# A change to a kernel

A Trainium2 kernel in raw Bass. Each change is traced through the code before it is run; then its result is given, and at the end why.

## The inputs

From the reference program:

~~~python
D_MODEL = 1024
BATCH = 1
SEQ = 512
DEPTH = 1
GRID_W = 64
CTX_LEN = 256
CTX_CHUNK = 64
N_MOD = 6
EPS = 1e-6
HG_HEADS = 8
HG_HEAD_K = 128
HG_HEAD_V = D_MODEL // HG_HEADS
HG_KEY = HG_HEADS * HG_HEAD_K
HG_VAL = HG_HEADS * HG_HEAD_V
GLA_HEADS = 4
GLA_KEY = D_MODEL // 2
GLA_VAL = D_MODEL
GLA_HEAD_K = GLA_KEY // GLA_HEADS
GLA_HEAD_V = GLA_VAL // GLA_HEADS
GLA_GATE_RANK = 16
GLA_GATE_NORMALIZER = 16.0
IN_SIZES = (HG_KEY, HG_KEY, HG_KEY, HG_VAL, HG_VAL,
            GLA_KEY, GLA_KEY, GLA_VAL, GLA_VAL, GLA_GATE_RANK, GLA_GATE_RANK,
            D_MODEL, D_MODEL)
D_IN = 3 * HG_KEY + 2 * HG_VAL + 2 * GLA_KEY + 2 * GLA_VAL + 2 * GLA_GATE_RANK + 2 * D_MODEL
PEER_HEADS = 8
PEER_N_KEYS = 128
PEER_EXPERTS = PEER_N_KEYS * PEER_N_KEYS
PEER_QUERY_DIM = 256
PEER_SUB_DIM = PEER_QUERY_DIM // 2
PEER_TOPK = 16
PEER_BLOCK = 128
DEPTH_2 = 2
N_EVEN = (DEPTH_2 + 1) // 2
N_ODD = DEPTH_2 // 2
NEG = -1e30
TINY = 1e-30
Q_BLOCK = 128
D_FF = 2816
MLA_HEADS = 8
def setup_inputs(seed=0):
    out = dict(first_inputs(seed))
    for name, value in second_inputs(seed + 1).items():
        if name != "x":
            out[name + "_2"] = value
    return out
def setup_inputs(seed=0):
    import zlib
    import numpy as np
    out = dict(_drawn_inputs(seed))
    spreads = {}
    factors = {'c_ctx': 3.71,
     'ada_b': 3.109,
     'hgrn_norm_g': 3.781,
     'gla_gk_w': 2.678,
     'gla_gk_b': 8.0,
     'gla_norm_g': 4.539,
     'norm_ffn_g': 8.0,
     'peer_wq': 3.046,
     'peer_k1': 3.13,
     'peer_k2': 3.118,
     'peer_u': 3.416,
     'peer_v': 3.049,
     'mix_norm_2': 2.823,
     'mla_q_a_norm_2': 8.0,
     'mla_kv_a_norm_2': 5.181,
     'mla_q_norm_2': 8.0,
     'mla_k_norm_2': 8.0,
     'dil_q_norm_2': 8.0,
     'dil_k_norm_2': 8.0,
     'swa_q_norm_2': 8.0,
     'swa_k_norm_2': 8.0,
     'swa_sinks_2': 112.893,
     'nsa_q_norm_2': 8.0,
     'nsa_k_norm_2': 8.0,
     'nsa_cmp_pos_2': 3.631}
    for name, (base, spread) in spreads.items():
        noise = np.random.default_rng([zlib.crc32(name.encode()), seed]).standard_normal(out[name].shape)
        drawn = base * np.exp(spread * noise) if base else spread * noise
        out[name] = jnp.asarray(drawn.astype(out[name].dtype))
    for name, factor in factors.items():
        out[name] = (out[name] * factor).astype(out[name].dtype)
    return out
~~~

## The kernel

This version passes the check below. Parts that the changes do not touch are left out, as marked.

~~~python
from contextlib import ExitStack
import numpy as np
import concourse.bass as bass
from concourse import mybir
ALU = mybir.AluOpType
ACTF = mybir.ActivationFunctionType
F32 = mybir.dt.float32
BF16 = mybir.dt.bfloat16
F32R = mybir.dt.float32r
U32 = mybir.dt.uint32
AX = mybir.AxisListType.X
NEG = -1e30
# ... lines 13 to 23 left out
ARENA = 53100
COLS = {}
_at = 0
for _n, _w in (("c", 16), ("ada_b", 48), ("mix_g", 8), ("lbl", 32), ("hg_g", 1), ("gkb", 8), ("gla_g", 2),
               ("ffn_g", 8), ("fin_g", 8), ("n1", 16), ("nm", 16), ("n2", 16), ("mqa", 2), ("mkva", 1),
               ("mq", 1), ("mk", 1), ("dq", 1), ("dk", 1), ("sq", 1), ("sk", 1), ("nq", 1), ("nk", 3),
               ("pos", 64), ("sink", 8)):
# ... lines 31 to 33 left out
CST = {}
_at = 0
for _n, _w in (("ident", 128), ("bd64", 128), ("ones", 128), ("iota", 128), ("causal", 512), ("cadd", 124),
               ("cmul", 124), ("rot", 96), ("cos", 512), ("sin", 512), ("flip", 128)):
# ... lines 38 to 41 left out
TABLES = (("swa", 8, 0, LT), ("nsa", 8, 8, LT), ("d1", 4, 0, LD1), ("d4", 4, 4, LD4), ("d16", 4, 8, LD4))
# ... lines 43 to 50 left out
    def wait_ge(self, sem, n):
        if n > self.got.get(sem.name, 0):
            self.got[sem.name] = n
            self.e.wait_ge(sem, n)
# ... lines 55 to 62 left out
def build(nc, I, out, scr, y_d, g_d, h_d, stop=None):
    with ExitStack() as ctx:
        def sem(name):
            return ctx.enter_context(nc.semaphore(name))
        arena = ctx.enter_context(nc.sbuf_tensor("arena", [128, ARENA], F32))
        base = nc.sbuf_base - 4 * ARENA
        banks = [ctx.enter_context(nc.psum_tensor(f"bank{i}", [128, 512], F32))[:, :] for i in range(8)]
        top = [0]
        def alloc(n, dt=F32):
            words = n if dt == F32 else (n * {BF16: 2, U32: 4}[dt] + 3) // 4
            a = top[0]
            top[0] += words
            assert top[0] <= ARENA, top[0]
            v = arena[:, a:a + words]
            return v if dt == F32 else v.bitcast(dt)
        n_r = [0]
        def alloc_r(n):
            top[0] += -(top[0] + base // 4) % 8
            a = top[0]
            top[0] += n
            assert top[0] <= ARENA, top[0]
            n_r[0] += 1
            return nc.alloc_sbuf_tensor_at(f"r{n_r[0]}", [128, n], F32R, offset=base + 4 * a)[:, :]
        def tiles(n, w, dt=F32):
            return [alloc(w, dt) for _ in range(n)]
# ... lines 88 to 110 left out
        acc = arena[:, ARENA - S:ARENA]
        hold = top[0]
        ident, bd64, ones, iota = (cst[:, CST[n][0]:CST[n][0] + 128] for n in ("ident", "bd64", "ones", "iota"))
# ... lines 114 to 201 left out
        def dve_normed(dve, q, dst, src, r, gain, tmp, shift=None):
            w = r.shape[1]
            for t in range(KT + 1):
# ... lines 205 to 208 left out
                if t:
                    k = t - 1
                    v = tmp[k % 4][:, 0:w]
                    hi, lo = dst[k]
# ... lines 213 to 218 left out
        def act_normed(act, q, dst, tmp, w, shift=None):
            for k in range(KT):
                act.wait_ge(s_hv, 8 * SCALED[q] + k + 1)
                if shift:
                    act.e.activation(dst[k][0], tmp[k % 4][:, 0:w], ACTF.Identity, bias=shift[k]).then_inc(s_hhi, 1)
                else:
                    act.e.activation(dst[k][0], tmp[k % 4][:, 0:w], ACTF.Copy).then_inc(s_hhi, 1)
# ... lines 226 to 252 left out
        mark = top[0]
        tmp0 = tiles(4, S)
# ... lines 255 to 257 left out
        top[0] = ARENA - 4 * LD1
        tb = tiles(2, LD1)
        ohp = tiles(2, LD1)
# ... lines 261 to 320 left out
        def pe_table(pe, i):
            for j, (t, a, b) in enumerate(chunks):
                if t == i:
                    _, nh, c0, _ = TABLES[i]
                    pe.wait_ge(s_oh[i % 2], 16 * (i // 2 + 1))
                    pe.wait_ge(s_tbc, j - 1)
                    pe.e.matmul(banks[5 + j % 2][0:nh, 0:b - a], relx[0:33, c0:c0 + nh], ohp[i % 2][0:33, a:b], start=True,
# ... lines 328 to 369 left out
        def dve_first(dve):
            dve.e.memset(eps, EPS)
            dve.e.memset(one, 1.0)
            dve.e.memset(relx[32:33, :], NEG)
            dve.wait_ge(s_cst, 32)
            dve.e.tensor_tensor(comb[0:4, :], ident[0:4, 0:2], ident[0:4, 2:4], ALU.add)
            dve.e.tensor_tensor(fg1, col("fin_g", 0, 8), col("n1", 0, 8), ALU.mult)
            for j, (nm, sc) in enumerate((("mq", 96 ** -0.5), ("dq", 0.125), ("sq", 0.125), ("nq", 0.125))):
                t = dve.e.tensor_scalar(gsc[:, j:j + 1], col(nm), sc, None, ALU.mult)
            t.then_inc(s_set, 1)
            dve.wait_ge(s_sil, 2)
            dve.e.tensor_tensor(sil4[:, :, 2:4], sil3, sil4[:, :, 0:2].bitcast(F32), ALU.subtract).then_inc(s_sil, 1)
            dve_low(dve, AHEAD)
            for b in range(5):
                if b < 4:
                    dve_low(dve, 4)
                for j, (t, a, e_) in enumerate(chunks):
                    if t == b:
                        nh = TABLES[b][1]
                        dve.wait_ge(s_tbm, j + 1)
                        dve.wait_ge(s_tab, 16 * (b - 1))
                        dve.e.tensor_copy(tb[b % 2][0:nh, a:e_], banks[5 + j % 2][0:nh, 0:e_ - a]).then_inc(s_tbc, 1)
                if b < 4:
                    dve_mod_add(dve, b, banks[4])
            dve_scaled(dve, 0, 8, "mix_g", 4)
            e0, e1 = lbt[:, 32:48], lbt[:, 48:64]
            l0, l1 = col("lbl", 0, 16), col("lbl", 16, 16)
            dve.e.tensor_tensor(lb, l0, l1, ALU.max).then_inc(s_lb, 1)
            dve.wait_ge(s_lb, 1)
            dve.e.tensor_tensor(e0, l0, lb, ALU.subtract).then_inc(s_lb, 1)
            dve.e.tensor_tensor(e1, l1, lb, ALU.subtract).then_inc(s_lb, 1)
            dve.wait_ge(s_lb, 4)
            dve.e.tensor_tensor(oml, e0, e1, ALU.add).then_inc(s_lb, 1)
            dve.wait_ge(s_lb, 5)
            dve.e.reciprocal(oml, oml).then_inc(s_lb, 1)
            dve.wait_ge(s_lb, 6)
            dve.e.tensor_tensor(lb, e0, oml, ALU.mult).then_inc(s_lb, 1)
            dve.wait_ge(s_lb, 7)
            dve.e.tensor_scalar(oml, lb, -1.0, 1.0, ALU.mult, ALU.add).then_inc(s_lb, 1)
            dve.wait_ge(s_m1, 2)
            dve.wait_ge(s_frms, 2)
            dve_normed(dve, 0, hl, xT, rx, [mod1[:, k, 0:1] for k in range(KT)], tmp0, [modt[:, k, 0:1] for k in range(KT)])
            dve.wait_ge(s_frms, 4)
            dve_normed(dve, 1, hcl, xc, rc, [mod1[:, k, 1:2] for k in range(KT)], tmp0,
                       [modt[:, k, 1:2] for k in range(KT)])
        top[0] = mark
# ... lines 416 to 431 left out
        mx1, mx2 = tiles(2, S), tiles(2, S)
        mx4, mkt = tiles(2, 768), tiles(2, 768)
        msg, mon, myb = [xflat[:, 3584:4096], alloc(S)], tiles(2, S), tiles(2, S)
# ... lines 435 to 437 left out
        cv = [sum(nv[:j]) for j in range(13)]
# ... lines 439 to 487 left out
        for j in range(12):
# ... lines 489 to 501 left out
            for d in range(2):
                in_ring(("s0", j, d), s_s0, 2 * j + d + 1)
                for g, span in enumerate(groups(j)):
                    for e_ in range(2):
                        in_ring(("st", j, d, g, e_), s_stt, 14 * j + 7 * d + span[-1] + 1)
# ... lines 507 to 562 left out
        def pe_core1(pe, j):
            for d in range(2):
                p0, p1 = pe_bank(pe, "kd", j, d, 0), pe_bank(pe, "kd", j, d, 1)
                pe.wait_ge(s_dd, 7 * (2 * j + d) + 6)
                for i in range(6):
                    o = p0[:, i * 128:(i + 1) * 128] if i < 4 else p1[:, (i - 4) * 128:(i - 3) * 128]
                    t = pe.e.transpose(o, mx4[d][:, i * 128:(i + 1) * 128], ident)
# ... lines 570 to 581 left out
        def pe_core2(pe, j):
            dv, v0 = 128 * nv[j], vcol(j)
            pe.wait_ge(s_V, 6 * (max(VAT[a] for a in VAT if a <= j) + 1))
            for d in range(2):
# ... lines 586 to 591 left out
                for g, span in enumerate(groups(j)):
                    two = [pe_bank(pe, "st", j, d, g, e_) for e_ in range(2)]
# ... lines 594 to 616 left out
        def pe_tail(pe, j):
            n = nv[j]
            for v in range(n):
                ps = pe_bank(pe, "y", j, v)
                pe.wait_ge(s_on, cv[j] + n)
                for i in range(4):
                    at = (i % (4 // n)) * 128 * n + 128 * v
                    t = pe.e.transpose(ps[:, 128 * i:128 * i + 128], mon[i * n // 4][:, at:at + 128], ident)
# ... lines 625 to 856 left out
        def dve_core2(dve, j):
            dv = 128 * nv[j]
            for d in range(2):
# ... lines 860 to 862 left out
                for g, span in enumerate(groups(j)):
                    dve.wait_ge(s_stp, n_grp[j] + d * len(groups(j)) + g + 1)
                    for n in span:
# ... lines 866 to 868 left out
                        dve.e.scalar_tensor_tensor(out=Sst[d][:, nxt, 0:dv], in0=Sst[d][:, c, 0:dv],
                                                   scalar=decs[j % 2][:, 8 * d + c:8 * d + c + 1],
                                                   in1=bank("st", j, d, g, c % 2)[:, w:w + dv], op0=ALU.mult,
# ... lines 872 to 925 left out
        top[0] = hold
        yR = [(alloc_r(S), alloc_r(S)) for _ in range(16)]
        ymR = [(alloc_r(S), alloc_r(S)) for _ in range(8)]
        tmp1 = tiles(4, S)
# ... lines 930 to 1024 left out
        top[0] = hold
        H = tiles(4, S)
        keepH = top[0]
# ... lines 1028 to 1032 left out
        keep = top[0]
# ... lines 1034 to 1049 left out
        top[0] = keep
        TC = 64
        stage = [alloc(128 * TC).rearrange("p (n t) -> p n t", n=128) for _ in range(2)]
        AB = [v.rearrange("p (j t n) -> p j t n", j=5, t=TG) for v in tiles(2, 5 * 128 * TG, BF16)]
        top[0] = keepH
        gates = tiles(4, S)
# ... lines 1056 to 1062 left out
        NE = sum(starts)
# ... lines 1064 to 1111 left out
        def pe_peer(pe):
# ... lines 1113 to 1120 left out
            for i in range(4):
# ... lines 1122 to 1129 left out
                for j in range(3):
                    t = pe.e.transpose(banks[j][:, i * 128:(i + 1) * 128], sel[:, j, :], ident)
# ... lines 1132 to 1235 left out
        def dve_select(dve, at):
            dt = [0]
            def step(t):
                dt[0] += 1
                t.then_inc(s_dt, 1)
                return dt[0]
            for i in range(4):
                for b4 in range(4):
# ... lines 1244 to 1246 left out
                    a = [step(dve.e.max(vals[:, n, 0:8], s_)) for n, _, s_ in k4]
                    b = []
                    for (n, r_, s_), a_ in zip(k4, a):
                        dve.wait_ge(s_dt, a_)
                        b.append(step(dve.e.match_replace(r_, vals[:, n, 0:8], s_, -3.0e38)))
                    for n, _, s_ in k4:
                        dve.e.max_index(idx[:, n, 0:8], vals[:, n, 0:8], s_)
                    dve_early(dve, at)
                    a = []
                    for (n, r_, _), b_ in zip(k4, b):
                        dve.wait_ge(s_dt, b_)
                        a.append(step(dve.e.max(vals[:, n, 8:16], r_)))
# ... lines 1259 to 1264 left out
                t = step(dve.e.tensor_copy(idxf, idx))
                for h4 in (range(4), range(4, 8)):
                    a = [step(dve.e.tensor_tensor(cand[:, h, :].rearrange("p (a b) -> p a b", a=16),
# ... lines 1268 to 1271 left out
                    for h, a_ in zip(h4, a):
                        dve.wait_ge(s_dt, a_)
                        b.append(step(dve.e.max(tops[:, h, 0:8], cand[:, h, :])))
                    dve_early(dve, at)
                    a = []
                    for h, b_ in zip(h4, b):
                        dve.wait_ge(s_dt, b_)
                        a.append(step(dve.e.match_replace(eqt[:, h, :], tops[:, h, 0:8], cand[:, h, :], -3.0e38)))
# ... lines 1280 to 1282 left out
                    for h, a_ in zip(h4, a):
                        dve.wait_ge(s_dt, a_)
                        b.append(step(dve.e.max(tops[:, h, 8:16], eqt[:, h, :])))
                    for h, b_ in zip(h4, b):
                        dve.wait_ge(s_dt, b_)
                        a = step(dve.e.max_index(topc[:, h, 8:16], tops[:, h, 8:16], eqt[:, h, :]))
# ... lines 1289 to 1292 left out
                a = step(dve.e.tensor_scalar(tab[:, 1, :], tc1, 15, None, ALU.bitwise_and))
                dve.wait_ge(s_dt, a)
                a = step(dve.e.tensor_copy(tabf, tab))
# ... lines 1296 to 1298 left out
                for half in range(2):
                    dve.wait_ge(s_dt, a)
                    a = step(dve.e.tensor_tensor(eq, tabf[:, half, :].unsqueeze(2).broadcast_to([128, 128, 16]), io16,
# ... lines 1302 to 1305 left out
                    a = step(dve.e.tensor_tensor(eq4, eq4, ix.unsqueeze(2).broadcast_to([128, 8, 16, 16]), ALU.mult))
                    dve_early(dve, at)
                    dve.wait_ge(s_dt, a)
                    a = step(dve.e.tensor_reduce(sel[:, half, :].unsqueeze(2), eq, AX, ALU.add))
# ... lines 1310 to 1314 left out
                a = step(dve.e.tensor_reduce(sm[:, 0:8].unsqueeze(2), sh, AX, ALU.add))
                dve.wait_ge(s_dt, a)
                a = step(dve.e.reciprocal(sm[:, 8:16], sm[:, 0:8]))
# ... lines 1318 to 1322 left out
            a = step(dve.e.tensor_copy(gT, banks[2]))
            for j in range(3):
                dve.wait_ge(s_dt, a)
                t = dve.e.tensor_copy(gs[:, j], gT.unsqueeze(2).broadcast_to([128, S, 2]))
                if j < 2:
                    a = step(t)
                    dve.wait_ge(s_dt, a)
                    a = step(dve.e.tensor_copy(gb, gs[:, j, :, 0]))
                    dve.wait_ge(s_dt, a)
                    a = step(dve.e.tensor_tensor(gT, gT, gb, ALU.subtract))
# ... lines 1333 to 1421 left out
        top[0] = hold
        tmpf = tiles(4, S)
# ... lines 1424 to 1536 left out
        class Norms:
            sq, sm, rms, out = (sem(f"norm_{n}") for n in ("square", "summed", "rms", "normed"))
            def __init__(self, tmp, items, before=None):
                self.tmp, self.items = tmp, items
                self.at = before.end() if before else 0
            def end(self):
                return self.at + len(self.items)
# ... lines 1544 to 1547 left out
            def pe_sum(self, pe, j):
                rows, mat, _, _, _, width, _ = self.items[j]
                pe.wait_ge(self.sq, self.at + j + 1)
                pe.wait_ge(self.rms, 2 * (self.at + j - 1) - 1)
                pe.e.matmul(banks[3 + j % 2][0:rows, 0:width], mat[0:rows, 0:rows], self.tmp[j % 2][0:rows, 0:width],
                            start=True, stop=True).then_inc(self.sm, 1)
            def act_norm(self, act, j):
                rows, _, n, _, _, width, _ = self.items[j]
                r = self.tmp[2 + j % 2][0:rows, 0:width]
                act.wait_ge(self.sm, self.at + j - 1)
                act.e.activation(self.tmp[j % 2][0:rows, 0:width], self.bank(j)[0:rows, 0:width], ACTF.Square).then_inc(self.sq, 1)
                act.wait_ge(self.sm, self.at + j + 1)
                act.wait_ge(self.out, self.at + j - 1)
                act.e.activation(r, banks[3 + j % 2][0:rows, 0:width], ACTF.Ln, scale=1.0 / n,
                                 bias=eps[0:rows, :]).then_inc(self.rms, 1)
                act.wait_ge(self.rms, 2 * (self.at + j) + 1)
                act.e.activation(r, r, ACTF.Exp, scale=-0.5).then_inc(self.rms, 1)
            def dve_norm(self, dve, j):
                rows, _, _, gain, dst, width, view = self.items[j]
                see = view or (lambda v: v)
                dve.wait_ge(self.rms, 2 * (self.at + j) + 2)
                dve.e.scalar_tensor_tensor(out=dst, in0=see(self.bank(j)[0:rows, 0:width]), scalar=gain[0:rows, :],
                                           in1=see(self.tmp[2 + j % 2][0:rows, 0:width]), op0=ALU.mult,
                                           op1=ALU.mult).then_inc(self.out, 1)
        def pe_by_tokens(pe, n_w, n, tok, free):
            free(pe)
            k = 0
            for _ in range(n_w):
                w = stream[n_pe[0]].shape[1]
                hi, lo = pe_weight(pe)
                for j in range(w // n):
                    c = slice(j * n, (j + 1) * n)
                    for i in range(4):
                        t = mm3(pe, banks[i][:, 0:n], [h_[k][:, tok(i)] for h_ in hR], (hi[:, c], lo[:, c]), k == 0,
                                k == KT - 1)
                    k += 1
# ... lines 1584 to 1593 stand in the diff
                    at += len(it["parts"])
                    self.turn_at.append(tt)
                    tt += (len(it["blocks"]) + 3) // 4
                self.part_at.append(at)
                self.turn_at.append(tt)
                self.pairs = []
                for j, it in enumerate(items):
                    if it["to"][0] == len(self.pairs):
                        self.pairs.append([])
                    self.pairs[it["to"][0]].append(j)
# ... lines 1604 to 1612 stand in the diff
                for a in range(n_p):
                    w = 0
                    at = [self.part_at[j + h] + a for h in range(2)]
                    for b in range(len(both[0][a][0])):
                        for h in range(2):
                            l, r, n = both[h][a][0][b]
                            pe.wait_ge(self.mx, at[h] - 2)
                            t = pe.e.matmul(banks[at[h] % 3][:, w:w + n], l, r, start=True, stop=True)
                            if b == len(both[0][a][0]) - 1:
                                t.then_inc(self.sc, 1)
                        w += n
            def pe_second(self, pe, j):
                blocks = self.items[j]["blocks"]
                pe.wait_ge(self.pr, self.at + j + 1)
                for a in range(0, len(blocks), 4):
                    g = self.turn_at[j] + a // 4
# ... lines 1629 to 1635 stand in the diff
                first, last = self.items[j]["ends"]
                pe.wait_ge(self.pt, self.turn_at[j + 2])
                if j == self.pairs[pair][0]:
                    pe.wait_ge(self.pair, self.pair_at + pair - 1)
                n_b = len(self.items[j]["blocks"])
                for b in range(n_b):
                    for h in range(2):
                        _, n, v = self.items[j + h]["blocks"][b]
                        o = banks[6 + pair % 2][64 * h:64 * h + 64, 128 * i:128 * i + 128]
                        t = pe.e.matmul(o, v, self.pts[(j + h) % len(self.pts)][0:n, 128 * b:128 * b + 128],
                                        start=first and b == 0, stop=last and b == n_b - 1)
                        if b == n_b - 1:
                            t.then_inc(self.av, 1)
            def width(self, j):
# ... lines 1650 to 1657 stand in the diff
                    act.e.activation(s_, s_, ACTF.Exp, bias=m[:, 2:3], accum_out=m[:, 3:4])
                    act.e.activation(m[:, 4:5], it["sink"], ACTF.Exp, bias=m[:, 2:3]).then_inc(self.ex, 1)
                else:
                    act.e.activation(s_, s_, ACTF.Exp, bias=m[:, 2:3]).then_inc(self.ex, 1)
            def act_second(self, act, j):
                blocks = self.items[j]["blocks"]
                pt = self.pts[j % len(self.pts)]
                act.wait_ge(self.av, self.at + j - len(self.pts) + 1)
                for a in range(0, len(blocks), 4):
                    g = self.turn_at[j] + a // 4
                    n, m = blocks[a][1], len(blocks[a:a + 4])
                    act.wait_ge(self.tr, g + 1)
                    act.e.activation(pt[0:n, 128 * a:128 * (a + m)], banks[3 + g % 3][0:n, 0:128 * m],
                                     ACTF.Copy).then_inc(self.pt, 1)
            def act_third(self, act, j, dst):
                pair = self.items[j]["to"][0]
# ... lines 1674 to 1695 stand in the diff
                    dve.wait_ge(self.sc, self.part_at[j - j % 2] + 2 * p + j % 2 + 1)
                    dve.e.tensor_tensor_reduce(sb[:, a:a + v], banks[q % 3][:, 0:v], bias, 1.0, NEG * 3, ALU.add, ALU.max,
                                               m[:, p:p + 1]).then_inc(self.mx, 1)
                    a += v
                dve.wait_ge(self.mx, self.part_at[j + 1])
                if len(it["parts"]) == 2:
                    step(dve.e.tensor_tensor(m[:, 0:1], m[:, 0:1], m[:, 1:2], ALU.max))
                    dve.wait_ge(self.st, n[0])
                if it["sink"] is not None:
# ... lines 1705 to 1749 stand in the diff
            hi, lo = sem("o_hi"), sem("o_lo")
            def __init__(self, w, oR, oT, tmp, u, at, gain):
                self.w, self.kts, self.oR, self.oT, self.tmp, self.u, self.gain = w, len(oR), oR, oT, tmp, u, gain
                self.before = at
            def weights(self):
                self.at = [weights([self.w[n]]) for n in range(8)]
            def pe(self, pe):
                u = self.u
                for n in range(8):
                    pe.wait_ge(s_x, 8 * u + n - 3 if n > 3 else 0)
                    pe_proj(pe, 1, self.kts, self.oR, banks[n % 4], lambda k: pe.wait_ge(self.lo, self.before + k + 1))
            def act(self, act):
                for k in range(self.kts):
                    act.e.activation(self.oR[k][0], self.oT[:, k, :], ACTF.Copy).then_inc(self.hi, 1)
                for n in range(8):
                    act_high(act)
                    act_updated(act, self.u, n, self.tmp, self.gain)
            def dve(self, dve):
                for k in range(self.kts):
                    dve.wait_ge(self.hi, self.before + k + 1)
                    dve.e.tensor_tensor(self.oR[k][1], self.oT[:, k, :], self.oR[k][0].bitcast(F32), ALU.subtract).then_inc(self.lo, 1)
                for n in range(8):
                    dve_low(dve)
                    dve.wait_ge(s_used, self.at[n])
                    dve.e.tensor_tensor(xT[:, n, :], banks[n % 4], xT[:, n, :], ALU.add).then_inc(s_x, 1)
                    if n:
                        dve_updated(dve, self.u, n - 1, self.tmp, self.gain)
                dve_updated(dve, self.u, 7, self.tmp, self.gain)
        top[0] = hold
# ... lines 1779 to 1788 stand in the diff
        cos, sin, rot = alloc(512), alloc(512), alloc(96)
        cq = alloc(2 * S).rearrange("p (j t) -> p j t", j=2)
        ckv, kr = alloc(S), alloc(S)
        qTa = alloc(8 * S).rearrange("p (j t) -> p j t", j=8)
        kTa = alloc(8 * S).rearrange("p (j t) -> p j t", j=8)
        Vm = alloc(4 * S).rearrange("p (i n) -> p i n", i=4)
        nb = tiles(2, S)
        top[0] = sc_at
        wqb = alloc(8 * 192).rearrange("p (h n) -> p h n", h=8)
        wkr = alloc(256)
        assert top[0] <= pts_at
        top[0] = pts_at
        wkvb = alloc(1024)
        turned = tiles(2, S)
        nb += tiles(2, S)
        assert top[0] <= pts_at + 4 * 768
        top[0] = mark_a
        T1 = [alloc(4 * 512).rearrange("p (h s) -> p h s", h=4) for _ in range(2)]
        T4 = alloc(4 * 2 * 128).rearrange("p (h j s) -> p h j s", h=4, j=2)
        dq = alloc(6 * S).rearrange("p (j t) -> p j t", j=6)
        dk = alloc(6 * S).rearrange("p (j t) -> p j t", j=6)
        dv_ = alloc(4 * 768).rearrange("p (i n) -> p i n", i=4)
        top[0] = mark_a + 5120
        oRa = [(alloc_r(S), alloc_r(S)) for _ in range(6)]
        s_lda, s_ldT4, s_ldT1 = sem("ld_mla"), sem("ld_T4"), [sem("ld_T1a"), sem("ld_T1b")]
        s_gsq, s_gsm, s_grm, s_gno = (sem(f"rank_{n}") for n in ("square", "summed", "rms", "normed"))
        s_krm, s_krc, s_qk, s_rtm, s_rts, s_vm, s_vmc, s_dv = (sem(n) for n in (
            "kr_product", "kr_copied", "qk_product", "rope_product", "rope_step", "v_product", "v_copied", "dil_v"))
        ab_used = {}
        def residues(v):
            return v.rearrange("p (t b) -> p b t", b=4)[:, :, ::-1]
        def tab_ap(name, offset, pattern):
            return bass.AP(scr.tensor, TAB_AT[name] + offset, pattern)
        na = Norms(ta, [
            (96, ones, 96, gsc[:, 0:1] if j % 2 == 0 else col("mk"), nb[j % 4][0:96, :], S, None) for j in range(16)])
# ... lines 1824 to 1830 stand in the diff
        def dilated(b, h):
            p = 64 * (h % 2)
            q_ = [dq[p:p + 64, (4 * g + h) // 2, slice(3 - b, S, 4)] for g in range(3)]
            k_ = [dk[p:p + 64, (4 * g + h) // 2, :] for g in range(3)]
            return item(
                [([(q_[0], k_[0], 512)], T1[b % 2][:, h, :]),
                 ([(q_[g], k_[g][:, residue(b)], 128) for g in (1, 2)], T4[:, h, :, :].rearrange("p j s -> p (j s)"))],
                [(128 * j, 128, dv_[:, j, 64 * h:64 * h + 64]) for j in range(4)]
                + [(512 + 128 * g, 128, dv_[:, b, 256 + 256 * g + 64 * h:320 + 256 * g + 64 * h]) for g in range(2)],
                (h // 2, h % 2, b))
        att_d = Attention(scores_a, pts_a, small_a, [dilated(b, h) for b in range(4) for h in range(4)], att_a)
        out_a = MixOut(I["abo"], oRa, oTa, ta, 4, 0, gains(*ffn_gain[1]))
        def ab_weights():
            for j in range(15):
                ab_used[j] = weights([I["abT"][j]])
            ab_used["v0"] = weights(split(I["wdv0"]))
            ab_used["v1"] = weights(split(I["wdv1"]))
            out_a.weights()
        def pool_ab(pool):
            pool.wait_ge(s_sqm, 2 * 3 + 2)
            for v, n in ((caus, "causal"), (cos, "cos"), (sin, "sin"), (rot, "rot")):
                pool.e.dma_start(v, I["cst"][:, CST[n][0]:CST[n][0] + CST[n][1]]).then_inc(s_lda, 16)
            pool.e.dma_start(wkr, I["wkr"]).then_inc(s_lda, 16)
            pool.e.dma_start(wkvb, I["wkvb"]).then_inc(s_lda, 16)
            pool.e.dma_start(wqb, I["wqb"].rearrange("h p n -> p h n")).then_inc(s_lda, 16)
            pool.wait_ge(att_a.pair, 4)
            for j, nm in enumerate(("d4", "d16")):
                pool.e.dma_start(T4[:, :, j, :], tab_ap(nm, 0, [[1, 128], [LD4, 4], [1, 128]])).then_inc(s_ldT4, 16)
            for b in range(4):
                if b > 1:
                    pool.wait_ge(att_d.mx, att_d.part_at[4 * (b - 1)])
                for h in range(4):
                    pool.e.dma_start(T1[b % 2][:, h, :],
                                     tab_ap("d1", h * LD1 + 3 - b, [[4, 128], [1, 512]])).then_inc(s_ldT1[b % 2], 16)
        def pe_ab(pe):
# ... lines 1866 to 1880 left out
            for t in range(18):
                if t < 16:
# ... lines 1883 to 1888 left out
                    else:
                        pe.wait_ge(s_krc, 1)
                        pe.e.matmul(o[0:64, :], wkvb[:, 64 * h:64 * h + 64], ckv, start=True, stop=True)
                        pe.e.matmul(o[64:96, :], ident[64:96, 64:96], kr[64:96, :], start=True, stop=True).then_inc(s_qk, 1)
# ... lines 1893 to 1905 left out
            att_a.pe(pe)
            for t in range(13):
                if t < 12:
                    if t == 0:
                        pe.wait_ge(att_a.mx, 32)
# ... lines 1911 to 1917 left out
            att_d.pe(pe)
            out_a.pe(pe)
        def act_ab(act):
# ... lines 1921 to 1946 left out
            att_a.act(act, [reverse(oTa[:, f, :]) for f in range(4)])
# ... lines 1948 to 1956 left out
            att_d.act(act, [residues(oTa[:, 4 + j, :]) for j in range(2)])
            act.wait_ge(att_a.pair, 4)
            act.wait_ge(att_d.pair, 6)
            out_a.act(act)
        def dve_ab(dve):
            dve.wait_ge(s_r, 8)
            dve_normed(dve, 4, hl, xT, ra, gains("nm", 0), ta)
            dve_low(dve, 2)
            dve.wait_ge(s_grm, 2)
            for j in range(2):
                dve.e.scalar_tensor_tensor(out=cq[:, j, :], in0=banks[j], scalar=col("mqa", j), in1=ta[2], op0=ALU.mult,
                                           op1=ALU.mult).then_inc(s_gno, 1)
            dve_low(dve)
            dve.wait_ge(s_grm, 4)
            dve.e.scalar_tensor_tensor(out=ckv, in0=banks[2], scalar=col("mkva"), in1=ra, op0=ALU.mult,
                                       op1=ALU.mult).then_inc(s_gno, 1)
            dve.wait_ge(s_lda, 112)
            for t in range(1, 18):
                if t <= 16:
                    dve.wait_ge(s_rts, 3 * (t - 1) - 9)
                    na.dve_norm(dve, t - 1)
                if t > 1:
                    j = t - 2
                    src, b, h = nb[j % 4][0:96, :], turned[j % 2][0:96, :], j // 2
                    dve.wait_ge(s_rtm, j + 1)
                    dve.e.tensor_tensor(b, banks[5 + j % 2][0:96, :], sin[0:96, :], ALU.mult).then_inc(s_rts, 1)
                    dve.e.tensor_tensor(src, src, cos[0:96, :], ALU.mult).then_inc(s_rts, 1)
                    dve.wait_ge(s_rts, 3 * j + 2)
                    dst = reverse(qTa[0:96, h, :]) if j % 2 == 0 else by_tile(kTa[0:96, h, :])
                    dve.e.tensor_tensor(dst, by_tile(src), by_tile(b), ALU.add).then_inc(s_rts, 1)
            att_a.dve(dve)
            dve.wait_ge(att_a.pair, 4)
            for j in range(12):
                dve_low(dve)
# ... lines 1991 to 1999 stand in the diff
        Ts = alloc(8 * 256).rearrange("p (h s) -> p h s", h=8)
        Tn = alloc(8 * 512).rearrange("p (h s) -> p h s", h=8)
        cm = alloc(248)
        flip = alloc(128)
        w2 = alloc(128)
# ... lines 2005 to 2016 stand in the diff
        sgc = alloc(4 * 24).rearrange("p (i n) -> p i n", i=4)
        oTc_at = top[0]
        oTc = alloc(8 * S).rearrange("p (f t) -> p f t", f=8)
        top[0] = cw1_at
        oRc = [(alloc_r(S), alloc_r(S)) for _ in range(8)]
        assert top[0] <= oTc_at
        tmp_of = {0: gates, 1: ta, 2: tmpf, 3: tc_}
        cw1 = [arena[:, cw1_at:cw1_at + 4096], arena[:, oTc_at:oTc_at + 4096]]
        s_ldc, s_ldcw = sem("ld_cd"), [sem("ld_cw1a"), sem("ld_cw1b")]
        s_z, s_blk, s_cg, s_cgel, s_ct, s_hid, s_kc, s_vcm, s_vc, s_vt, s_fl, s_sgc = (sem(f"cd_{n}") for n in (
            "z", "block", "cmp_product", "cmp_gelu", "cmp_turned", "cmp_hidden", "kc_product", "vc_product", "vc", "v",
            "gate_product", "gate"))
        cd_used = {}
        cd_order = [11, 12, 0, 1, 2, 3, 4, 5, 6, 7, 8, 9, 10]
        nc_ = Norms(tc_, [
            *((128, bd64, 64, gsc[:, 2:3], reverse(sq_[:, j, :]), S, by_tile) for j in range(4)),
            (128, bd64, 64, col("sk"), sk_, S, None),
            *((128, bd64, 64, gsc[:, 3:4], reverse(nq_[:, j, :]), S, by_tile) for j in range(4)),
            (128, bd64, 64, col("nk", 1), ks_, S, None), (128, bd64, 64, col("nk", 2), kw_, S, None),
            (128, bd64, 64, col("nk", 0), kc_, 31, None)], nd)
        def windowed(g, r, i):
            p, h, q0 = 64 * g, 4 * g + r, max(i - 1, 0)
            n = 128 * (i + 1 - q0)
            return item([([(sq_[p:p + 64, r, natural(i)], sk_[p:p + 64, 128 * q0:128 * i + 128], n)], Ts[:, h, 256 - n:256])],
                        [(128 * j, 128, vt[:, q0 + j, p:p + 64]) for j in range(i + 1 - q0)], (r, g, i),
                        sink=col("sink", h))
        def sparse(g, r, i):
            p, h, n = 64 * g, 4 * g + r, 128 * (i + 1)
            q_, to = nq_[p:p + 64, r, natural(i)], (4 + r, g, i)
            out_ = [item([([(q_, kc_[p:p + 64, :], 31)], cm[:, 31 * i:31 * i + 31])], [(0, 31, vc[0:31, p:p + 64])], to,
                         cmul=cm[:, 124 + 31 * i:155 + 31 * i], gate=sgc[:, i, 3 * h:3 * h + 1], ends=(True, False))]
            for j, kk, v0 in ((1, ks_, 128), (2, kw_, 256)):
                out_.append(item([([(q_, kk[p:p + 64, 0:n], n)], Tn[:, h, 512 - n:512])],
                                 [(128 * b, 128, vt[:, b, v0 + p:v0 + p + 64]) for b in range(i + 1)], to,
                                 gate=sgc[:, i, 3 * h + j:3 * h + j + 1], ends=(False, j == 2)))
            return out_
        att_c = Attention(scores_c, pts_c, small_c,
                          [windowed(g, r, i) for r in range(4) for i in range(4) for g in range(2)]
                          + [x for r in range(4) for i in range(4) for two in zip(sparse(0, r, i), sparse(1, r, i))
                             for x in two], att_d)
# ... lines 2057 to 2071 left out
        def pe_cd(pe):
            pe_first_two(pe, [banks[0], banks[1]], pe_h(pe, 7))
            for j in range(2):
# ... lines 2075 to 2082 left out
                for g in range(2):
                    t = pe.e.transpose(banks[6 + j][:, 31 * g:31 * g + 31], tc_[2 + j][0:31, 128 * g:128 * g + 128],
                                       ident[0:31, 0:31])
# ... lines 2086 to 2113 left out
        def act_cd(act):
# ... lines 2115 to 2146 left out
            act.wait_ge(att_c.pair, 14)
            out_c.act(act)
        def dve_cd(dve):
# ... lines 2150 to 2168 left out
            dve.wait_ge(att_c.pair, 14)
# ... lines 2170 to 2210 left out
        def _(eng):
            dve = Engine(eng)
            dve_first(dve)
# ... lines 2214 to 2244 left out
def constants():
# ... lines 2246 to 2259 left out
    put("ident", np.eye(128, dtype=f))
# ... lines 2261 to 2268 left out
    put("cmul", ok.astype(f))
# ... lines 2270 to 2286 left out
    s_, q = p % 64, np.arange(64)
    tri = np.stack([np.tile((s_[:, None] <= q[None, :])[:, None, :], (1, 4, 1)),
                    np.tile((s_[:, None] >= q[None, :])[:, None, :], (1, 4, 1))], 1)
# ... lines 2290 to 2297 left out
def lay(x, c, ctx, c_ctx, ada_w, ada_b, norm_mix_g, w_in, hgrn_lb_logits, hgrn_norm_g, gla_gk_w, gla_gk_b, gla_norm_g,
# ... lines 2299 to 2309 left out
    parts = {
# ... lines 2311 to 2321 left out
        "sink": np.tile(swa_sinks_2[0][None], (128, 1)),
    }
    o = constants()
    o["cols"] = np.concatenate([parts[n] for n in COLS], 1)
# ... lines 2326 to 2366 left out
    return {k: np.ascontiguousarray(v) for k, v in o.items()}
STOP = None
def kernel(**inputs):
# ... lines 2370 to 2373 left out
    laid = lay(**{k: _np.asarray(v) for k, v in inputs.items()})
    nc = _bacc.Bacc("TRN2", target_bir_lowering=False, num_devices=1)
    arrays, aps = {}, {}
    for name, a in laid.items():
# ... lines 2378 to 2388 left out
~~~

## The check

Each version is built for the chip and then run in the instruction-level simulator with its race detector on. The run must end, and the outputs must be finite and agree with the reference within bounds. A version can fail by a data race, a semaphore race, a deadlock, NaN or inf, wrong values, a read of memory that it has not written, or a refusal by the build. The simulator fills memory that was never written with NaN and refuses most reads of bytes that still belong to an earlier tile. The race detector takes semaphore waits and drains, with what follows from them, as order. Queue order serves between TensorE's matmuls and transposes, except in the row-tile case below; on another engine it does not order a compute instruction's write after an earlier compute instruction's read, whatever the distance. It also counts as data races, when nothing orders them, two engines on one PSUM bank and 32-partition quadrant, reads included; two matmuls from different row tiles of one tiling mode into one bank and quadrant; and two Pool instructions in which different Q7 cores both read or both write the same 16 partitions, the cores being counted from each operand's start partition. A wait on an engine's compute instruction covers its earlier compute instructions. Most reads of SBUF or PSUM bytes last written under another tensor's name are refused, padding included.

## Change 1, to the kernel above

~~~diff
--- before.py
+++ after.py
@@ -1584,10 +1584,11 @@
                 t.then_inc(s_used, 1)
         class Attention:
             sc, mx, ex, pr = (sem(f"att_{n}") for n in ("scores", "max", "exp", "prob"))
-            tr, pt, av, pair, st = (sem(f"att_{n}") for n in ("turned", "prob_t", "out", "pair", "step"))
+            tr, pt, av, pair, st, sb = (sem(f"att_{n}") for n in ("turned", "prob_t", "out", "pair", "step", "scale_step"))
             def __init__(self, scores, pts, small, items, before=None):
                 self.scores, self.pts, self.small, self.items = scores, pts, small, items
-                self.at, at, tt, self.pair_at, self.step_at = before.ends() if before else (0, 0, 0, 0, 0)
+                self.delay = 2 * (len(scores) // 2 - 1)
+                self.at, at, tt, self.pair_at, self.step_at, self.scale_at = before.ends() if before else (0, 0, 0, 0, 0, 0)
                 self.part_at, self.turn_at = [], []
                 for it in items:
                     self.part_at.append(at)
@@ -1604,9 +1605,9 @@
             def ends(self):
                 n = len(self.items)
                 return (self.at + n, self.part_at[n], self.turn_at[n], self.pair_at + len(self.pairs),
-                        self.step_at + sum(sum(self.n_steps(j)) for j in range(n)))
+                        self.count_first(n), self.count_scale(n))
             def span(self):
-                return range(0, len(self.items) + 4, 2)
+                return range(0, len(self.items) + self.delay + 2, 2)
             def pe_first(self, pe, j):
                 both = [self.items[j]["parts"], self.items[j + 1]["parts"]]
                 n_p = len(both[0])
@@ -1629,7 +1630,7 @@
                     pe.wait_ge(self.pt, g - 2)
                     for n4, (c0, n, _) in enumerate(blocks[a:a + 4]):
                         t = pe.e.transpose(banks[3 + g % 3][0:n, 128 * n4:128 * n4 + 128],
-                                           self.scores[j % 4][:, c0:c0 + n], ident)
+                                           self.scores[j % len(self.scores)][:, c0:c0 + n], ident)
                     t.then_inc(self.tr, 1)
             def pe_third(self, pe, j):
                 pair, _, i = self.items[j]["to"]
@@ -1650,8 +1651,8 @@
                 return sum(n for prods, _ in self.items[j]["parts"] for _, _, n in prods)
             def act_first(self, act, j):
                 it, m, w = self.items[j], self.small[j % len(self.small)], self.width(j)
-                s_ = self.scores[j % 4][:, 0:w]
-                act.wait_ge(self.st, self.count_first(j))
+                s_ = self.scores[j % len(self.scores)][:, 0:w]
+                act.wait_ge(self.st, self.count_first(j + 1))
                 if it["cmul"] is None and it["sink"] is None:
                     act.e.activation(s_, s_, ACTF.Exp, bias=m[:, 2:3], accum_out=m[:, 3:4]).then_inc(self.ex, 1)
                 elif it["cmul"] is None:
@@ -1674,22 +1675,20 @@
                 if j == self.pairs[pair][-1]:
                     act.wait_ge(self.av, self.at + j + 1)
                     act.e.activation(dst[pair], by_tile(banks[6 + pair % 2]), ACTF.Copy).then_inc(self.pair, 1)
-            def n_steps(self, j):
-                it = self.items[j]
-                to_exp = (len(it["parts"]) == 2) + (it["sink"] is not None) + 1
-                rest = (it["sink"] is not None) + 3 * (it["cmul"] is not None) + 1 + (it["gate"] is not None)
-                return to_exp, rest
             def count_first(self, j):
-                return self.step_at + sum(sum(self.n_steps(i)) for i in range(j)) + self.n_steps(j)[0]
+                return self.step_at + sum((len(it["parts"]) == 2) + (it["sink"] is not None) + 1 for it in self.items[:j])
+            def count_scale(self, j):
+                return self.scale_at + sum((it["sink"] is not None) + 3 * (it["cmul"] is not None) + 1
+                                           + (it["gate"] is not None) for it in self.items[:j])
             def dve_first(self, dve, j):
                 it, m, w = self.items[j], self.small[j % len(self.small)], self.width(j)
-                sb = self.scores[j % 4]
-                n = [self.step_at + sum(sum(self.n_steps(i)) for i in range(j))]
+                sb = self.scores[j % len(self.scores)]
+                n = [self.count_first(j)]
                 def step(t):
                     t.then_inc(self.st, 1)
                     n[0] += 1
                 a = 0
-                dve.wait_ge(self.tr, self.turn_at[max(j - 3, 0)])
+                dve.wait_ge(self.tr, self.turn_at[max(j - len(self.scores) + 1, 0)])
                 for p, (prods, bias) in enumerate(it["parts"]):
                     q = self.part_at[j] + p
                     v = sum(x for _, _, x in prods)
@@ -1705,45 +1704,57 @@
                     step(dve.e.tensor_tensor(m[:, 0:1], m[:, 0:1], it["sink"], ALU.max))
                     dve.wait_ge(self.st, n[0])
                 step(dve.e.tensor_scalar(m[:, 2:3], m[:, 0:1], -1.0, None, ALU.mult))
+            def dve_second(self, dve, j):
+                it, m, w = self.items[j], self.small[j % len(self.small)], self.width(j)
+                sb = self.scores[j % len(self.scores)]
+                n = [self.count_scale(j)]
+                def step(t):
+                    t.then_inc(self.sb, 1)
+                    n[0] += 1
                 dve.wait_ge(self.ex, self.at + j + 1)
                 if it["sink"] is not None:
                     step(dve.e.tensor_tensor(m[:, 3:4], m[:, 3:4], m[:, 4:5], ALU.add))
-                    dve.wait_ge(self.st, n[0])
+                    dve.wait_ge(self.sb, n[0])
                 if it["cmul"] is not None:
                     step(dve.e.tensor_tensor(sb[:, 0:w], sb[:, 0:w], it["cmul"], ALU.mult))
-                    dve.wait_ge(self.st, n[0])
+                    dve.wait_ge(self.sb, n[0])
                     step(dve.e.tensor_reduce(m[:, 3:4], sb[:, 0:w], AX, ALU.add))
-                    dve.wait_ge(self.st, n[0])
+                    dve.wait_ge(self.sb, n[0])
                     step(dve.e.tensor_scalar(m[:, 3:4], m[:, 3:4], 1e-30, None, ALU.max))
-                    dve.wait_ge(self.st, n[0])
+                    dve.wait_ge(self.sb, n[0])
                 step(dve.e.reciprocal(m[:, 5:6], m[:, 3:4]))
-                dve.wait_ge(self.st, n[0])
+                dve.wait_ge(self.sb, n[0])
                 if it["gate"] is not None:
                     step(dve.e.tensor_tensor(m[:, 5:6], m[:, 5:6], it["gate"], ALU.mult))
-                    dve.wait_ge(self.st, n[0])
+                    dve.wait_ge(self.sb, n[0])
                 dve.e.tensor_scalar(sb[:, 0:w], sb[:, 0:w], m[:, 5:6], None, ALU.mult).then_inc(self.pr, 1)
             def pe(self, pe):
                 for t in self.span():
                     if t < len(self.items):
                         self.pe_first(pe, t)
-                    if 0 <= t - 2 < len(self.items):
-                        self.pe_second(pe, t - 2)
-                        self.pe_second(pe, t - 1)
-                    if 0 <= t - 4:
-                        self.pe_third(pe, t - 4)
+                    if 0 <= t - self.delay < len(self.items):
+                        self.pe_second(pe, t - self.delay)
+                        self.pe_second(pe, t - self.delay + 1)
+                    if 0 <= t - self.delay - 2:
+                        self.pe_third(pe, t - self.delay - 2)
             def act(self, act, dst):
                 for t in self.span():
+                    if 0 <= t - self.delay < len(self.items):
+                        self.act_second(act, t - self.delay)
+                        self.act_second(act, t - self.delay + 1)
                     if t < len(self.items):
                         self.act_first(act, t)
                         self.act_first(act, t + 1)
-                    if 0 <= t - 2 < len(self.items):
-                        self.act_second(act, t - 2)
-                        self.act_second(act, t - 1)
-                    if 0 <= t - 4:
-                        self.act_third(act, t - 3, dst)
+                    if 0 <= t - self.delay - 2:
+                        self.act_third(act, t - self.delay - 1, dst)
             def dve(self, dve):
-                for j in range(len(self.items)):
-                    self.dve_first(dve, j)
+                for t in range(len(self.items) + 2):
+                    self.dve_item(dve, t)
+            def dve_item(self, dve, t):
+                if t < len(self.items):
+                    self.dve_first(dve, t)
+                if t > 1:
+                    self.dve_second(dve, t - 2)
         def item(parts, blocks, to, sink=None, cmul=None, gate=None, ends=(True, True)):
             return dict(parts=parts, blocks=blocks, to=to, sink=sink, cmul=cmul, gate=gate, ends=ends)
         class MixOut:
@@ -1779,10 +1790,12 @@
         ta = tiles(4, S)
         ra = alloc(S)
         sc_at = top[0]
+        scores_m = tiles(6, 512)
+        top[0] = sc_at
         scores_a = tiles(4, 768)
         pts_at = top[0]
         pts_a = tiles(4, 768)
-        small_a = tiles(6, 8)
+        small_a = tiles(8, 8)
         oTa = alloc(6 * S).rearrange("p (f t) -> p f t", f=6)
         mark_a = top[0]
         caus = alloc(512)
@@ -1824,7 +1837,7 @@
         nd = Norms(ta, [
             (128, bd64, 64, gsc[:, 1:2] if j < 6 else col("dk"), dq[:, j, ::-1] if j < 6 else dk[:, j - 6, :], S, None)
             for j in range(12)], na)
-        att_a = Attention( scores_a, pts_a, small_a, [
+        att_a = Attention(scores_m, pts_a, small_a, [
             item([([(qTa[0:96, h, natural(i)], kTa[0:96, h, 0:128 * (i + 1)], 128 * (i + 1))], caus[:, 384 - 128 * i:512])],
                  [(128 * j, 128, Vm[:, j, 64 * h:64 * h + 64]) for j in range(i + 1)], (h // 2, h % 2, i))
             for f in range(4) for i in range(4) for h in (2 * f, 2 * f + 1)])
@@ -1991,9 +2004,9 @@
                 nd.dve_norm(dve, j)
             dve_low(dve, 6)
             dve.wait_ge(s_ldT4, 32)
-            for j in range(16):
-                dve.wait_ge(s_ldT1[j // 4 % 2], 64 * (j // 8 + 1))
-                att_d.dve_first(dve, j)
+            for j in range(18):
+                dve.wait_ge(s_ldT1[min(j, 15) // 4 % 2], 64 * (min(j, 15) // 8 + 1))
+                att_d.dve_item(dve, j)
             dve.wait_ge(att_d.pair, 6)
             out_a.dve(dve)
         top[0] = hold
@@ -2005,12 +2018,13 @@
         tc_ = tiles(4, S)
         rcd = alloc(S)
         scores_c, pts_c = tiles(4, 512), tiles(4, 512)
-        small_c = tiles(6, 8)
+        small_c = tiles(8, 8)
         cw1_at = top[0]
         sq_ = alloc(4 * S).rearrange("p (j t) -> p j t", j=4)
         nq_ = alloc(4 * S).rearrange("p (j t) -> p j t", j=4)
         sk_, ks_, kw_, kc_ = alloc(S), alloc(S), alloc(S), alloc(31)
         vt = alloc(4 * 408).rearrange("p (i n) -> p i n", i=4)
+        scores_c += [arena[:, top[0] + a:top[0] + a + 512] for a in (0, 512)]
         blk = alloc(2 * 32 * 31).rearrange("p (j l c) -> p j l c", j=2, l=32)
         hid = alloc(4 * 31).rearrange("p (j c) -> p j c", j=4)
         vc = alloc(128)
~~~

### Trace

1. The hunks in order. (a) A new semaphore `sb` ("scale_step"), `self.delay`, `self.scale_at`. (b) `ends()` and `span()` use `count_first`, `count_scale` and `delay`. (c) `pe_second`, `act_first` and `dve_first` take scores slot `j % len(self.scores)`; `act_first` waits `st` at `count_first(j + 1)`. (d) `n_steps` is replaced by two counters. (e) `dve_first` is split, and `dve_second` counts on `sb`. (f) The `act` loop is reordered, the `pe` loop keeps its call order and takes its offsets from `self.delay`, and `dve` calls `dve_item`, which runs first(t), then second(t-2). (g) `scores_m` is 6x512 over `scores_a`; `small_a` becomes 8. (h) `att_a` uses `scores_m`. (i) `dve_ab` runs 18 trips for `att_d`. (j) `small_c` becomes 8, and `scores_c` gains two slots over `blk`.

2. Unpacking. The generator gives six names for `tr, pt, av, pair, st, sb`. `ends()` returns six values, and `__init__` unpacks six. In `dve_second` the local `sb` is the tile and `self.sb` is the semaphore, so nothing is shadowed.

3. Counters against steps. `dve_first` steps once for two parts, once for a sink and once for the negated maximum, as `count_first` sums. `dve_second` steps: sink 1, cmul 3, reciprocal 1, gate 1, as `count_scale` sums. For `att_a` each item gives 1 and 1, so after 32 items both are 32, where `att_d` starts. `act_first(0)` waits `st >= 1`, the first item's last step. Only the DVE increments either semaphore, in queue order, so no foreign increment can meet a wait.

4. Deadlock with 6 slots (`delay = 4`)? PE t=0: first(0,1). PE t=2: first(2,3), whose item 3 waits `mx >= 1`. PE t=4: first(4,5), second(0,1). second(0) needs `pr` from the DVE at t=2, which needs `ex` from ACT t=0. ACT t=4 opens with act_second(0,1), waiting `tr` from PE t=4. PE first(5) waits `mx >= 3`, i.e. DVE first(2), and that needs no `tr` from an item. DVE first(6) waits `turn_at[1]`, the transposes of item 0, done at PE t=4. PE t=6 adds third(0), waiting `pt` for items 0 and 1 from ACT t=4. In the middle, ACT t=8 runs act_second(4), needing `av` of item 0 from PE t=6. The last trip is t=36: third(30) and act_third(31). `range(0, 32 + 6, 2)` includes 36. Every wait points backwards.

5. Deadlock with 4 slots (`att_d`, `delay = 2`, two parts, two turns per item)? PE trip t: first(t,t+1). Item t+1's second part has index 2t+3 and waits `mx >= 2t+1`, met by DVE first(t) part 0. That DVE call follows second(t-3), whose `ex` comes from ACT trip t-4 for even t. It also waits `turn_at[t-3]`, transposed at PE trip t-2. PE second(t-1) needs DVE second(t-1), which runs at DVE t+1 after first(t+1). That first waits `turn_at[t-2]`, items up to t-3, which PE trip t-2 turned; its scores come from PE first(t), already issued. It also needs `ex` of item t-1 from ACT trip t-2.

6. The four turns there: the fourth waits `pt` for the first of the same trip. ACT now issues act_second(t-2) at the head of its trip, and that needs only `tr` and `av` of item t-6, made at PE trip t-2. ACT trip t-2's act_first(t-1) needs DVE first(t-1), scored by PE trip t-2. Last trips: t=16 and t=18 run second(14,15), then third(14). No cycle exists.

7. Scores slot reuse. DVE first(j) waits `turn_at[j - len + 1]`, all transposes of items up to j-len. Those PE transposes waited `pr` of their item, so the older DVE and ACT accesses are ordered too. At the `att_a` to `att_d` border, `scores_a[0]` (words 0..767) overlaps `scores_m[0]` and `[1]`. `max(...,0)` gives `att_d.turn_at[0]`, the end of all `att_a` turns. Closed.

8. Small slot reuse at distance 8. DVE first(8) writes `m[:,0]` and `m[:,2]`. ACT read `m[:,2]` of item 0, but DVE waited `ex` in second(0) at t=2. The DVE's own read of `m[:,0]` precedes `st`, then ACT, then that `ex`. ACT's accumulator write of `m[:,3]` in act_first(8) follows DVE second(0)'s reads through `st`, incremented later on the DVE. `m[:,5]` written in second(8) against the old `pr` read: first(8) waited `tr`, which followed `pr`. All edges are semaphores, which matters because the Trainium skill, under VectorE's DRAIN, says the drain does not make a same-engine read-after-write safe. The dependent steps inside `dve_second` each keep a wait on `self.sb`; first's dependent steps keep theirs on `self.mx` or `self.st`.

9. Space and overlay in ab. 6x512 = 3072 words = 4x768, so `scores_m` ends at `pts_at`. The largest width is 512 for `att_a`. The old tenants `wqb` (1536) and `wkr` (256) sit below. Could PE still read them at the first scores write? DVE first(0) waits `sc` from `att_a.pe`, after the projections on the PE queue, and a wait covers earlier PE work. `nb` and `turned` under `pts_a` are read by the DVE before `att_a.dve`; ACT passed `st` in act_first(0) before act_second(0). Sound.

10. Does the removed ACT order lose a pts guard? `act_second` still waits `av >= at + j - 3`, one per pts slot. At `att_d` j=0 this is item 28 of `att_a`, slot 0's last user. Nothing is lost.

11. PSUM. Score bank at%3 still waits `mx >= at-2`, and alternate row tiles of `att_c` and `att_d` reuse a bank only after that wait. Banks 3..5 wait `pt >= g-2`. Banks 6 and 7 wait `pair`. None is altered by the longer delay.

12. The overlay in cd. `scores_c[4]` and `[5]` take the first 1024 of `blk`'s 1984 words, so `hid` and `vc` are clear. Who still reads `blk` when DVE first(4) writes? The compression products are PE work; sparse items need `kc_`, and their PE calls are inside the one `att_c` schedule. DVE first(4) waits `sc` of item 4, covering earlier PE reads. The lines that use `blk` and call `att_c` are left out, so this rests on that order.

13. `oRc` starts at `cw1_at` and spans 8192 words; the extra slots lie at about 7295..8319, so they overlap. `out_c` writes only after `att_c.pair >= 14`: 4+2+8 pairs. The last pair follows `av`, after every transpose. `oRc` is written under its own name before being read. The extra 16 words per small list are a multiple of 8, so `alloc_r` alignment is kept, and growth is small.

14. `dve_ab` trips 16 and 17: `min(j, 15)` gives `s_ldT1[1]` at 128, already reached. The T1 reloads still wait `mx`, for items 0..3 at b=2 and items 0..7 at b=3, and dve_second does not read T1. Skipping nothing, second(14) and second(15) run.

15. Weighing. No race, cycle or count error appears. The riskiest access is the write of `scores_c[4]` over `blk`, closed by the `self.sc` wait in `dve_first`; it is also the one with hidden neighbours. The run is expected to pass.

Verdict before the run: it passes the check (chance of passing: 87 in 100).

### Result

The version passed the check. It also gave the right result on a Trainium2 chip.

## Why change 1 passed

A near version deadlocked:

~~~text
DeadlockException: Deadlock detected!
simulate(): machine quiescent with 65 timeline(s) still parked — deadlock:
  core 0 I-1272: parked on SemWait { wait: SyncWait { sync_type: semaphore, id: 105, ant_name: Some("w_lo"), wait_mode: sem_ge_imm, wait_value: Some(518), wait_reg: None }, receive_overhead_ns: 0 }
  core 0 I-14017: parked on SemWait { wait: SyncWait { sync_type: semaphore, id: 210, ant_name: Some("att_scores"), wait_mode: sem_ge_imm, wait_value: Some(37), wait_reg: None }, receive_overhead_ns: 7 }
[cut]
~~~

From that version to this one:

~~~diff
--- before.py
+++ after.py
@@ -1731,9 +1731,9 @@
             def pe(self, pe):
                 for t in self.span():
+                    if t < len(self.items):
+                        self.pe_first(pe, t)
                     if 0 <= t - self.delay < len(self.items):
                         self.pe_second(pe, t - self.delay)
                         self.pe_second(pe, t - self.delay + 1)
-                    if t < len(self.items):
-                        self.pe_first(pe, t)
                     if 0 <= t - self.delay - 2:
                         self.pe_third(pe, t - self.delay - 2)
~~~

The tightest order is `att_d`, where four score slots give `self.delay` = 2. DVE trip t runs `dve_first(dve, t)`, then `dve_second(dve, t - 2)`, so item t-2's `pr` comes only after item t's scores have been consumed. PE trip t must therefore issue `self.pe_first(pe, t)` before `self.pe_second(pe, t - self.delay)`, and the code does.

The near version has those two calls swapped. At t = 2 its PE sits in `pe_second` for item 0 on `pr`. The DVE owes that `pr` after `dve_first` of item 2, which waits `part_at[2]` + 0 + 0 + 1. `att_a` has 32 one-part items and the first two `att_d` items have two parts each, so this is 32 + 4 + 1 = 37. That is the message's "att_scores" wait value. The scores that would raise it come from `pe_first(pe, 2)`, queued behind the blocked `pe_second`.

`att_a` gets past the swap because its delay is 4: at PE trip 4, items 0 and 1 need only scores of items 2 and 3, issued at trip 2. The "w_lo" wait at 518 is likely an engine stuck behind the same cycle; the message does not say.

The deciding rule comes from the code: blocking waits on in-order queues. The message shows one wait of the cycle, the one at 37; the PE's wait on `pr` is not in the printed part and follows from the code.

The trace in hindsight. The forecast was right. Step 5 decided it: DVE second(t-1) follows first(t+1), and "its scores come from PE first(t), already issued". That is the edge the near version breaks, though there the block comes one item earlier, at second(t-2), which needs DVE first(t). Step 12 rested on left-out lines for the uses of `blk` and the call of `att_c`. The pass settles, for the simulator, the doubt about `scores_c[4]` and `scores_c[5]` over `blk`; the chip's correct result is reported separately. Step 15 named that overlay as riskiest, while the call order in `pe` was the tighter spot.

To carry over. When a loop is split into software-pipelined stages across engines, check each engine's call order within a trip at the smallest delay in use: a stage that blocks on a consumer must come after the stage that feeds that consumer, if what it waits for depends on what that stage issues in the same trip.
